# A change to a kernel

A Trainium2 kernel in raw Bass. Each change is traced through the code before it is run; then its result is given, and at the end why.

## The inputs

From the reference program:

~~~python
D_MODEL = 1024
BATCH = 1
SEQ = 256
DEPTH = 2
SSM_WIDTH = D_MODEL // 2
SSM_GROUP = 16
SSM_GROUPS = SSM_WIDTH // SSM_GROUP
SSM_STATE = 64
ATTN_WIDTH = D_MODEL - SSM_WIDTH
ATTN_HEAD_DIM = 64
ATTN_HEADS = ATTN_WIDTH // (2 * ATTN_HEAD_DIM)
IN_COLS = SSM_WIDTH + 3 * ATTN_WIDTH
D_FF = 2752
N_EXPERTS = 8
TOP_K = 2
D_FF_EXPERT = 3584
N_DENSE = (DEPTH + 1) // 2
N_MOE = DEPTH // 2
Q_BLOCK = 128
NORM_EPS = 1e-6
STEP_MIN = 1e-3
STEP_MAX = 1e-1
kernel_name = "hymba_style_s5_diffattn_moe_encoder"
~~~

The reference program's inputs, by name, type and shape:

~~~text
x: float32 [1, 256, 1024]
g_mix: float32 [2, 1024]
w_in: float32 [2, 1024, 2048]
ssm_lambda_re: float32 [2, 2, 32, 64]
ssm_lambda_im: float32 [2, 2, 32, 64]
ssm_log_step: float32 [2, 2, 32]
ssm_b_re: float32 [2, 2, 32, 64, 16]
ssm_b_im: float32 [2, 2, 32, 64, 16]
ssm_c_re: float32 [2, 2, 32, 16, 64]
ssm_c_im: float32 [2, 2, 32, 16, 64]
ssm_d: float32 [2, 512]
w_glu: float32 [2, 512, 512]
b_glu: float32 [2, 512]
g_ssm_out: float32 [2, 512]
lambda_q1: float32 [2, 64]
lambda_k1: float32 [2, 64]
lambda_q2: float32 [2, 64]
lambda_k2: float32 [2, 64]
g_subln: float32 [2, 128]
w_out: float32 [2, 1024, 1024]
g_ffn: float32 [2, 1024]
dense_w_gate: float32 [1, 1024, 2752]
dense_w_up: float32 [1, 1024, 2752]
dense_w_down: float32 [1, 2752, 1024]
w_router: float32 [1, 1024, 8]
b_router: float32 [1, 8]
moe_w_gate: float32 [1, 8, 1024, 3584]
moe_w_up: float32 [1, 8, 1024, 3584]
moe_w_down: float32 [1, 8, 3584, 1024]
g_final: float32 [1024]
~~~

## The kernel

This version passes the check below. Parts that the changes do not touch are left out, as marked.

~~~python
import math
from contextlib import ExitStack
import numpy as np
import concourse.bass as bass
from concourse import mybir
ALU = mybir.AluOpType
ACT = mybir.ActivationFunctionType
F32 = mybir.dt.float32
F32R = mybir.dt.float32r
I32 = mybir.dt.int32
U32 = mybir.dt.uint32
AX = mybir.AxisListType
P = 128
D = 1024
KT = D // P
SEQ = 256
TT = SEQ // P
DEPTH = 2
SW = 512
FT = SW // P
GROUP, STATE = 16, 64
NG = SW // GROUP
GP = NG // 2
ST = GP * 2
PAIRS = GP // 2
NCH = SEQ // 2
HEADS, HD = 4, 64
# ... lines 28 to 32 left out
RING = 6
AHEAD = 4
SKIP = 3
LENT = (2, 5)
PLACE = (0, 1, 4, 2, 3, 5)
CAP = P
EPS = 1e-6
ROUND = 1.5 * 2.0 ** 23
INV2PI = 1.0 / (2.0 * math.pi)
TWOPI = 6.283185
GELU_C = math.sqrt(2.0 / math.pi)
LINIT = [0.8 - 0.6 * math.exp(-0.3 * i) for i in range(DEPTH)]
SLOPES = [2.0 ** (-8.0 * (h + 1) / HEADS) for h in range(HEADS)]
C_ID, C_ONE, C_TRI, C_T, C_E8, C_DIST = 0, 128, 256, 384, 512, 528
# ... lines 47 to 66 stand in the diff
            work += [(f"map{h}.{m}", "A") for m in range(2)]
        elif at == T_TURN:
# ... lines 69 to 82 stand in the diff
    FIRST.setdefault(_s, _i)
RING0, RINGN = 4, 4
SCATTER = (4, 5, 7, 4)
LAST = NE - 1
NOROW = LAST * CAP
FULL = SEQ * 2 // (CAP + 1)
def unit(l, stage, k=0):
    return l * UL + FIRST[stage] + k
def emptied(u):
    who = UNITS[u % UL][1]
    return who, (u // UL) * sum(w == who for _, w in UNITS) + sum(w == who for _, w in UNITS[:u % UL + 1])
def bank(u):
    return RING0 + u % RINGN
def pieces_before(m):
    return 3 * NC_D + 3 * NC_E * m
def encoder(nc, x, consts, rows, params, bmat, cmat, dmat, wmix, wglu, wrouter, wffn, tokens, results, out):
    with ExitStack() as ctx:
# ... lines 100 to 104 left out
        ps = ctx.enter_context(nc.psum_tensor("ps", [P, 8, 512], F32))
        X = sb("X", [P, TT, D])
        hn = sb("hn", [P, TT, D])
        hT = sb("hT", [P, KT, SEQ])
        raw = sb("raw", [P, RING, PIECE])
        cst = sb("cst", [P, C_DIST])
        exact = sb("exact", [P, P + TT * SEQ], F32R)
        par = sb("par", [P, DEPTH, Q_N])
        wr = sb("wr", [P, KT, NE])
# ... lines 114 to 123 left out
        xh = sb("xh", [P, KT, SEQ], F32R)
        xl = sb("xl", [P, KT, SEQ], F32R)
        hidh = sb("hidh", [P, 2, SEQ], F32R)
        hidl = sb("hidl", [P, 2, SEQ], F32R)
        hv = sb("hv", [P, 2, HC])
        pick = sb("pick", [P, 2, TT, CAP])
        wT = sb("wT", [P, SEQ])
        ybuf = sb("ybuf", [P, D])
        scope[0].close()
        scope[0] = ctx
        bw = sb("bw", [P, PAIRS, 2, 2, P])
        cw = sb("cw", [P, 2, ST, 64])
        loc = sb("loc", [P, PAIRS, P])
        phase = sb("phase", [P, 2, SEQ])
        turns = sb("turns", [P, 2, 2, SEQ])
        trig = sb("trig", [P, 3, 3, SEQ])
# ... lines 140 to 144 left out
        uT = sb("uT", [P, FT, SEQ])
        yq = uT
        qk = sb("qk", [P, 2, HEADS, SEQ])
        mixw = sb("mixw", [P, 2, KT, 512])
        cyt = sb("cyt", [P, KT + 2 * FT, SEQ])
        half = [hT[:, 4 * k:4 * k + 4].rearrange("p f t -> p (f t)") for k in range(2)]
        lent = raw[:, PLACE[LENT[0]]:PLACE[LENT[-1]] + 1].rearrange("p b n -> p (b n)")
        def part(at, *shape):
            names = "abcd"[:len(shape)]
            sizes = dict(zip(names, shape))
            flat = lent[:, at * SEQ:at * SEQ + math.prod(shape) * SEQ]
            return flat.rearrange(f"p ({' '.join(names)} t) -> p {' '.join(names)} t", **sizes)
        ri2 = part(0, 2)
# ... lines 158 to 166 stand in the diff
        wg = qk[:].rearrange("p a (f b) t -> p (a f) (b t)", b=2)
        cat, yt, th = cyt[:, 0:KT], cyt[:, KT:KT + FT], cyt[:, KT + FT:KT + 2 * FT]
        bt = cyt[:].rearrange("p (k r) (d m) -> p k r d m", k=PAIRS, d=2)
        bth = cyt[:].rearrange("p (k r) (d a j h) -> p k r d a j h", k=PAIRS, d=2, a=2, j=2)
        ident = cst[:, C_ID:C_ID + P]
        ones = cst[:, C_ONE:C_ONE + P]
        identr, distr = exact[:, 0:P], exact[:, P:P + TT * SEQ]
        names = """in_x0 in_x1 in_cst in_par in_b in_c in_glu in_wr out_done unit_done emptied_act emptied_dve act_chain
            dve_chain sumsq rstd hn_ready small_act small_dve cw_ready phase_ready frac_ready trig_ready bu_ready
            bu_read bu_turned ri_ready scanned summed c_done gin gtanh g_ready gss_done gss_root qs_ready
            score_ready sums_ready diag_ready normed cat_ready hi_done lo_done piece_done xh_done xl_done silu_done
            hv_ready turned hid_hi hid_lo dense_added lg_done routed_exp ex_done picked weighed gathered wt_done
# ... lines 179 to 181 left out
            result_added final_gain""".split()
# ... lines 183 to 186 left out
        def chunk(l, k):
            return 6 * l + k
        def last_use(c):
            return unit(c // 6, "zu", 1) if c % 6 == 0 else unit(c // 6, f"zqkv{2 * (c % 6) - 1}")
        def mix_wait(eng, c):
            eng.wait_ge(mix_full[c % 2], 16 * (c // 2 + 1))
        class Stack:
# ... lines 194 to 202 left out
            def chunk(self, c, g):
                return self.m * NC_E + g * 2 + (self.c0 + c)
# ... lines 205 to 207 left out
            def walk(self, eng, step):
                order = [("A", 0), ("B", 0)]
                for c in range(1, self.n):
                    order += [("A", c), ("B", c), ("D", c - 1)]
                order.append(("D", self.n - 1))
# ... lines 213 to 229 left out
        def _(sp):
# ... lines 231 to 234 left out
            def mix(l, k):
                c = chunk(l, k)
                if k >= 2:
                    sp.wait_ge(s["unit_done"], last_use(c - 2) + 1)
                sp.dma_start(mixw[:, c % 2], wmix[l, k]).then_inc(mix_full[c % 2], 16)
            def glu(l):
                sp.wait_ge(s["unit_done"], unit(l, f"map{HEADS - 1}.1") + 1)
                sp.dma_start(wg, wglu[l]).then_inc(s["in_glu"], 16)
            def spread_u(l):
                sp.wait_ge(s["u_zero"], l + 1)
                sp.wait_ge(s["emptied_act"], emptied(unit(l, "zu", 1))[1])
# ... lines 246 to 255 left out
            def gather_y(l, ft):
# ... lines 257 to 260 left out
                for b in range(2):
                    for a in range(2):
                        for j in range(2):
                            at, to = 64 * a + 32 * j, 32 * (2 * b + a)
                            sp.dma_start(yq[to:to + 32, ft, j * NCH:(j + 1) * NCH],
                                         th[at:at + 32, ft, b * NCH:(b + 1) * NCH]).then_inc(s["in_yq_last" if ft == FT - 1 else "in_yq"], 16)
            def mixer(l, ahead, returned):
                mix(l, 0)
                sp.dma_start(cyt[:], bmat[l]).then_inc(s["in_b"], 16)
# ... lines 270 to 273 left out
                sp.dma_start(loc[:], dmat[l]).then_inc(s["in_d"], 16)
# ... lines 275 to 282 left out
                glu(l)
# ... lines 284 to 294 left out
            first = [((q + SKIP) % RING, q) for q in range(RING)]
            mixer(0, [f for f in first if f[0] not in LENT], [f for f in first if f[0] in LENT])
# ... lines 297 to 306 left out
            sp.dma_start(results[NOROW:NOROW + 1], rows[0:1, 2 * D:3 * D]).then_inc(s["y_out"], 16)
# ... lines 308 to 329 left out
        def _(pool):
            pool.dma_start(identr, consts[:, C_ID:C_ID + P]).then_inc(s["in_exact"], 16)
            pool.dma_start(distr, consts[:, C_DIST:C_DIST + TT * SEQ]).then_inc(s["in_exact"], 16)
            for l in range(DEPTH):
                for i in range(GP):
# ... lines 335 to 339 left out
                    nc.gpsimd.tensor_tensor(ro[:, b, 0], st[:, n % 3], trig[:, n % 3, 0:1, :].to_broadcast([P, 2, SEQ]),
# ... lines 341 to 347 left out
            pool.dma_start(ybuf[:], rows[:, 0:D]).then_inc(s["gain_in"], 16)
# ... lines 349 to 366 left out
            pool.dma_start(half[0], rows[:, D:2 * D]).then_inc(s["final_gain"], 16)
        @block.scalar
        def _(act):
            chain = [0]
            def link(ins):
                chain[0] += 1
                ins.then_inc(s["act_chain"], 1)
                act.wait_ge(s["act_chain"], chain[0])
# ... lines 375 to 378 left out
            def norm_roots(m, tokens_ready):
                act.wait_ge(s["dve_chain"], 1)
                nc.scalar.activation(col[:, 89:90], col[:, 17:18], ACT.Sqrt)
                for t in range(TT):
# ... lines 383 to 385 left out
                    nc.scalar.activation(col[:, 8 + t:9 + t], col[:, 4 + t:5 + t], ACT.Sqrt).then_inc(s["small_act"], 1)
# ... lines 387 to 391 left out
            def ffn_roots(l):
                act.wait_ge(s["frstd"], l + 1)
                nc.scalar.activation(col[:, 8:10], col[:, 4:6], ACT.Sqrt).then_inc(s["small_act"], 1)
            def norm_empty(l, stage, gain):
                for k in (1, 3):
                    full(unit(l, stage, k))
                    for j in range(2):
                        f = 2 * k + j
                        ins = nc.scalar.activation(hT[:, f, :], ps[:, bank(unit(l, stage, k)), j * 256:j * 256 + 256],
                                                   ACT.Copy, scale=par[:, l, gain + f:gain + f + 1])
                    ins.then_inc(s["emptied_act"], 1)
            def phases(l, i):
# ... lines 404 to 407 left out
                for d in range(2):
                    turn = small[:, 4, 2 * i + d:2 * i + d + 1]
                    c = slice(d * NCH, (d + 1) * NCH)
                    nc.scalar.activation(phase[:, 0, c], cst[:, C_T:C_T + NCH], ACT.Copy, scale=turn)
# ... lines 412 to 415 left out
            def nearest(l, i):
# ... lines 417 to 419 left out
                nc.scalar.activation(turns[:, i % 2], phase[:], ACT.Copy, bias=ROUND).then_inc(s["phase_ready"], 1)
# ... lines 421 to 434 left out
            def attention(l, h, at):
                if at == T_EXP:
                    if h >= 2:
                        full(unit(l, f"turn{h - 2}"))
                    for m in range(2):
                        act.wait_ge(s["score_ready"], 2 * (HEADS * l + h) + m + 1)
                        pb = ps[:, bank(unit(l, f"map{h}.{m}"))]
                        for q in range(TT):
                            c = 4 * (h % 2) + 2 * m + q
                            ins = nc.scalar.activation(S[:, h % 2, m, q], pb[:, q * SEQ:(q + 1) * SEQ], ACT.Exp,
                                                       bias=col[:, 64 + c:65 + c], scale=-SLOPES[h],
                                                       accum_out=col[:, 72 + c:73 + c])
                        ins.then_inc(s["emptied_act"], 1)
                elif at == T_DIAG:
                    act.wait_ge(s["sums_ready"], HEADS * l + h + 1)
                    if h:
                        full(unit(l, f"turn{h - 1}"))
                    for m in range(2):
                        for q in range(TT):
                            c = 80 + 4 * (h % 2) + 2 * m + q
                            ins = nc.scalar.activation(diag[:, m, q], ident, ACT.Copy, scale=col[:, c:c + 1])
                    ins.then_inc(s["diag_ready"], 1)
                elif at == T_TURN:
                    u = unit(l, f"turn{h}")
                    full(u)
                    nc.scalar.activation(AT, ps[:, bank(u)].rearrange("p (k t) -> p k t", k=TT),
                                         ACT.Copy).then_inc(s["emptied_act"], 1)
                elif at == T_OUT:
# ... lines 463 to 469 stand in the diff
                act.wait_ge(raw_full[slot], stack.loads(j, g))
                at_least(act, "piece_done", q - (RING - 1))
                nc.scalar.activation(wh[slot], raw[:, PLACE[slot]], ACT.Copy).then_inc(s["hi_done"], 1)
            def stream(stack, nt, more, hooks=None, middle=None):
                w = nt * P
                def hidden_upper(c, g):
                    act.wait_ge(s["turned"], stack.chunk(c, g) + 1)
                    nc.scalar.activation(hidh[:, :, 0:w], ps[:, 6, 0:2 * w].rearrange("p (a t) -> p a t", a=2),
                                         ACT.Copy).then_inc(s["hid_hi"], 1)
                def step(j, g, kind, c):
                    if j == 3 * stack.n - 1:
# ... lines 481 to 485 left out
                    if kind == "A" and c:
                        hidden_upper(c - 1, g)
                    if kind == "B":
                        k = stack.chunk(c, g)
# ... lines 490 to 502 left out
            for l in range(DEPTH):
# ... lines 504 to 519 left out
                for k in range(2):
                    u = unit(l, "zu", k)
                    full(u)
                    nc.scalar.activation(uT[:, 2 * k:2 * k + 2, :], ps[:, bank(u)].rearrange("p (a t) -> p a t", a=2),
                                         ACT.Copy).then_inc(s["emptied_act"], 1)
                for k in range(PAIRS):
                    u = unit(l, "bt", k)
                    full(u)
                    nc.scalar.activation(bw[:, k], ps[:, bank(u)].rearrange("p (r d m) -> p r d m", r=2, d=2),
                                         ACT.Copy).then_inc(s["emptied_act"], 1)
                phases(l, 1)
                trigs(l, 0, lambda: nearest(l, 1))
                for i in range(STEPS):
                    if i + 2 < GP:
                        phases(l, i + 2)
                        trigs(l, i + 1, lambda: nearest(l, i + 2))
# ... lines 536 to 549 stand in the diff
                            else:
# ... lines 551 to 562 stand in the diff
                            if i == HEAD_AT[h] + at:
                                attention(l, h, at)
                    if i % 4 == 1 and 1 < i < GP + 2:
                        gelu_tanh(l, i // 4 - 1)
                stack = Stack(None if l == 0 else 0)
                act.wait_ge(s["c_done"], GP * (l + 1))
                upper(stack, 0, 0)
                upper(stack, 1, 0)
                for k in range(2):
                    u = unit(l, "glu", k)
                    full(u)
                    for j in range(2):
                        f = 2 * k + j
                        ins = nc.scalar.activation(th[:, f], ps[:, bank(u), j * 256:j * 256 + 256], ACT.Tanh,
                                                   bias=col[:, 20 + f:21 + f], scale=0.25)
                    ins.then_inc(s["emptied_act"], 1)
                act.wait_ge(s["gss_done"], l + 1)
                nc.scalar.activation(col[:, 32:34], ps[:, 2, 0:TT], ACT.Sqrt, bias=col[:, 19:20],
                                     scale=1.0 / SW).then_inc(s["gss_root"], 1)
                ffn_squares(l)
                if l == 0:
                    for k in range(4):
                        u = unit(l, "fnorm", k)
                        full(u)
                        for j in range(2):
                            f = 2 * k + j
                            ins = nc.scalar.activation(xh[:, f], ps[:, bank(u), j * 256:j * 256 + 256], ACT.Copy,
# ... lines 590 to 592 left out
                    nc.scalar.activation(col[:, 90:91], col[:, 17:18], ACT.Copy).then_inc(s["emptied_act"], 2)
                else:
                    norm_empty(l, "fnorm", Q_GFFN)
# ... lines 596 to 602 left out
            def gather(m):
                act.wait_ge(s["gathered"], m + 1)
                nc.scalar.activation(xh[:, :, 0:CAP], ps[:, 4:6].rearrange("p b (a t) -> p (b a) t", a=4),
                                     ACT.Copy).then_inc(s["xh_done"], 1)
            def evict(p):
# ... lines 608 to 610 left out
                nc.scalar.activation(ybuf[:, 0:512], ps[:, 2], ACT.Copy, scale=gates[:, one(p)]).then_inc(s["acc_act"], 1)
# ... lines 612 to 616 left out
            def expert(m, prev, more):
                stack = Stack(m)
                def middle():
                    if more:
                        gather(m + 1)
                    else:
                        act.wait_ge(s["wt_done"], m - LAST + 1)
                        nc.scalar.activation(wT[:], ps[:, 7, 0:SEQ], ACT.Copy).then_inc(s["wt_ready"], 1)
                hooks = {0: lambda: evict(m - 1), 1: lambda: ship(m - 1)} if prev else None
                stream(stack, 1, more, hooks, middle)
                if not more:
                    act.wait_ge(s["piece_done"], stack.piece(3 * NC_E, 0))
                    act.wait_ge(s["y_out"], 16 * NE)
                    nc.scalar.activation(ybuf[:, 0:512], ps[:, 2], ACT.Copy).then_inc(s["acc_act"], 1)
# ... lines 631 to 650 left out
        def _(dve):
            chain = [0]
            def link(ins):
                chain[0] += 1
                ins.then_inc(s["dve_chain"], 1)
                dve.wait_ge(s["dve_chain"], chain[0])
# ... lines 657 to 666 left out
            def norm_scale(m, done="hn_ready", gain=None):
                for t in range(TT):
                    dve.wait_ge(s["sumsq"], TT * m + t + 1)
                    ts(col[:, 4 + t:5 + t], col[:, 2 * t:2 * t + 1], 1.0 / D, EPS, ALU.mult, ALU.add).then_inc(s["rstd"], 1)
                    small_act()
                    link(nc.vector.reciprocal(col[:, 6 + t:7 + t], col[:, 8 + t:9 + t]))
# ... lines 673 to 679 left out
            def ffn_scale(l):
                dve.wait_ge(s["fsumsq"], l + 1)
                ts(col[:, 4:6], col[:, 0:4:2], 1.0 / D, EPS, ALU.mult, ALU.add).then_inc(s["frstd"], 1)
                small_act()
                nc.vector.reciprocal(col[:, 6:8], col[:, 8:10]).then_inc(s["scale_ready"], 1)
                dve.wait_ge(s["scale_ready"], l + 1)
            def norm_empty(l, stage, gain):
                for k in (0, 2):
                    u = unit(l, stage, k)
                    full(u)
                    for j in range(2):
                        f = 2 * k + j
                        ins = ts(hT[:, f, :], ps[:, bank(u), j * 256:j * 256 + 256],
# ... lines 693 to 697 left out
            def scalars(l):
# ... lines 699 to 732 left out
                nc.vector.reciprocal(sm[:, 11], sm[:, 11])
# ... lines 734 to 779 left out
            def local(l):
                dve.wait_ge(s["in_d"], 16 * (l + 1))
                for d in range(2):
                    u = unit(l, f"loc{d}")
                    full(u)
                    for a in range(2):
                        at, to = 64 * a + 32 * d, 64 * a + 32 * (1 - d)
                        blk = loc[at:at + 32, :, to:to + 32]
                        got = ps[at:at + 32, bank(u)].rearrange("p (k a n) -> p k a n", a=2, n=32)[:, :, a, :]
# ... lines 789 to 795 left out
            def gelu_in(l, ft):
                dve.wait_ge(s["c_done"], GP * l + 4 * (ft + 1))
                y = ps[:, 2 + ft % 2, 0:SEQ]
# ... lines 799 to 802 left out
            def gelu_out(l, ft):
                dve.wait_ge(s["gtanh"], FT * l + ft + 1)
                stt(th[:, ft], th[:, ft], 1.0, ps[:, 2 + ft % 2, 0:SEQ], ALU.add, ALU.mult).then_inc(s["g_ready"], 1)
            def rotate_in(l, i):
# ... lines 807 to 815 left out
                tt(bu, bu, trig[:, n % 3, 0:1, :].to_broadcast([P, 2, SEQ]), ALU.mult).then_inc(s["bu_turned"], 1)
# ... lines 817 to 821 left out
            def scan(l, i):
# ... lines 823 to 826 left out
                for d in range(2):
                    decay = small[:, 16, 2 * i + d:2 * i + d + 1].to_broadcast([P, NCH])
                    for r in range(2):
                        c = r * SEQ + d * NCH
# ... lines 831 to 833 left out
            def score(l, h, m):
                u = unit(l, f"map{h}.{m}")
                full(u)
                c, least = 64 + 4 * (h % 2) + 2 * m, col[:, 34 + 2 * m:36 + 2 * m]
                at_least(dve, "score_ready", 2 * (HEADS * l + h) + m - 1)
                link(nc.vector.tensor_reduce(least, ps[:, bank(u)].rearrange("p (a t) -> p a t", a=TT), axis=AX.X, op=ALU.min))
                ts(col[:, c:c + 2], least, SLOPES[h], None, ALU.mult).then_inc(s["score_ready"], 1)
            def sums(l, h):
                c = 4 * (h % 2)
                dve.wait_ge(s["emptied_act"], emptied(unit(l, f"map{h}.1"))[1])
                link(nc.vector.reciprocal(col[:, 80 + c:84 + c], col[:, 72 + c:76 + c]))
                ts(col[:, 82 + c:84 + c], col[:, 82 + c:84 + c], col[:, 14:15], None, ALU.mult).then_inc(s["sums_ready"], 1)
# ... lines 846 to 853 stand in the diff
                    full(u)
                    if b:
                        dve.wait_ge(s["emptied_dve"], emptied(unit(l, f"atn{b - 1}.{k}"))[1])
                    xs = X[:, k // 2, (k % 2) * 512:(k % 2) * 512 + 512]
                    tt(xs, xs, ps[:, bank(u)], ALU.add).then_inc(s["emptied_dve"], 1)
            def lower(stack, j, g):
                dve.wait_ge(s["hi_done"], stack.piece(j, g) + 1)
                slot = stack.slot(j)
                tt(wl[slot], raw[:, PLACE[slot]], wh[slot].bitcast(F32), ALU.subtract).then_inc(s["lo_done"], 1)
            def stream(stack, nt, more, hooks=None, middle=None):
                w = nt * P
                def hidden_lower(c, g):
                    dve.wait_ge(s["hid_hi"], stack.chunk(c, g) + 1)
                    tt(hidl[:, :, 0:w], ps[:, 6, 0:2 * w].rearrange("p (a t) -> p a t", a=2),
                       hidh[:, :, 0:w].bitcast(F32), ALU.subtract).then_inc(s["hid_lo"], 1)
                def step(j, g, kind, c):
# ... lines 870 to 875 left out
                    if kind == "A" and c:
                        hidden_lower(c - 1, g)
                    if kind == "B":
                        k = stack.chunk(c, g)
# ... lines 880 to 889 left out
            for l in range(DEPTH):
# ... lines 891 to 902 left out
                for i in range(STEPS):
                    for h in range(HEADS):
                        if i == HEAD_AT[h] + T_SUMS:
# ... lines 906 to 914 left out
                    for h in range(HEADS):
                        if i == HEAD_AT[h] + 1:
                            score(l, h, 0)
                            score(l, h, 1)
                    for b in range(HEADS // 2):
                        if i == OMS_AT[b] + 1:
# ... lines 921 to 930 left out
                for k in range(2):
                    dve.wait_ge(s["emptied_act"], emptied(unit(l, "glu", k))[1])
# ... lines 933 to 941 left out
                link(nc.vector.reciprocal(col[:, 92:94], col[:, 32:34]))
                for k in range(4):
# ... lines 944 to 947 left out
                    stt(xs, ps[:, bank(u)], col[:, 92 + t:93 + t], xs, ALU.mult, ALU.add).then_inc(s["emptied_dve"], 1)
                if l:
                    nc.vector.memset(col[:, 61:62], 0.0).then_inc(s["mixer_done"], 1)
                    norm_empty(l, "fnorm", Q_GFFN)
                else:
                    for k in range(4):
                        u = unit(l, "fnorm", k)
                        dve.wait_ge(s["xh_part"], k + 1)
                        for j in range(2):
                            f = 2 * k + j
                            ins = stt(xl[:, f], ps[:, bank(u), j * 256:j * 256 + 256],
# ... lines 959 to 1002 left out
            link(nc.vector.reciprocal(col[:, 54:56], col[:, 42:44]))
# ... lines 1004 to 1033 left out
            def row_lists():
                at = rt[:, 6]
                link(ts(tmp, e8, -1.0, None, ALU.is_lt))
                link(ts(lg, at, float(CAP), None, ALU.is_lt))
                link(tt(tmp, tmp, lg, ALU.mult))
                link(stt(lg, e8, float(CAP), at, ALU.mult, ALU.add))
                link(ts(lg, lg, float(CAP), None, ALU.add))
                link(tt(tmp, tmp, lg, ALU.mult))
                for k, chosen in enumerate((oh0, oh1)):
# ... lines 1043 to 1080 left out
            def evict(p):
                dve.wait_ge(s["piece_done"], Stack(p).piece(3 * NC_E, 0))
                dve.wait_ge(s["y_out"], 16 * (p + 1))
                ts(ybuf[:, 512:D], ps[:, 3], gates[:, one(p)], None, ALU.mult).then_inc(s["acc_dve"], 1)
            def expert(m, e, part, prev, more):
# ... lines 1086 to 1092 left out
                def later():
# ... lines 1094 to 1098 left out
                    elif part == 0:
# ... lines 1100 to 1107 left out
                if not more:
                    dve.wait_ge(s["piece_done"], stack.piece(3 * NC_E, 0))
                    dve.wait_ge(s["y_out"], 16 * NE)
                    nc.vector.tensor_copy(ybuf[:, 512:D], ps[:, 3]).then_inc(s["acc_dve"], 1)
# ... lines 1112 to 1139 left out
        def _(pe):
            mm = nc.tensor.matmul
            def free(u):
                if u >= RINGN:
                    who, n = emptied(u - RINGN)
                    pe.wait_ge(s["emptied_act" if who == "A" else "emptied_dve"], n)
            def empty_wait(u):
                who, n = emptied(u)
                pe.wait_ge(s["emptied_act" if who == "A" else "emptied_dve"], n)
# ... lines 1149 to 1152 left out
            def turn_tokens(l, stage, rows, t):
                for k in range(4):
                    u = unit(l, stage, k)
                    if t == 0:
                        free(u)
                    for j in range(2):
                        f = 2 * k + j
                        ins = nc.tensor.transpose(ps[:, bank(u), j * 256 + t * P:j * 256 + (t + 1) * P],
# ... lines 1161 to 1163 left out
            def ht_ready(l, stage):
                empty_wait(unit(l, stage, 2))
                empty_wait(unit(l, stage, 3))
            def project(l, u, c, k):
                free(u)
                for j in range(2):
                    n = 2 * k + j
                    for f in range(KT):
                        ins = mm(ps[:, bank(u), j * 256:j * 256 + 256], mixw[:, c % 2, f, n * P:(n + 1) * P],
                                 hT[:, f, :], start=(f == 0), stop=(f == KT - 1))
                ins.then_inc(s["unit_done"], 1)
                return ins
            def turn_b(l):
                pe.wait_ge(s["lamb_ready"], l + 1)
                for k in range(PAIRS):
                    u = unit(l, "bt", k)
                    free(u)
                    for r in range(2):
                        for d in range(2):
                            at = (2 * r + d) * P
                            ins = nc.tensor.transpose(ps[:, bank(u), at:at + P], bt[:, k, r, d], ident)
                    ins.then_inc(s["unit_done"], 1)
            def bu(l, i):
# ... lines 1187 to 1190 left out
                for d in range(2):
                    u = ush[q:q + 64, k, NCH:0:-1] if d else ush[q:q + 64, k, 0:NCH]
                    for r in range(2):
                        c = r * SEQ + d * NCH
                        ins = mm(ps[:, i % 2, c:c + NCH], bw[q:q + 64, k, r, d, :], u, start=True, stop=True,
                                 tile_position=(q, 0))
                ins.then_inc(s["bu_ready"], 1)
            def local(l, d):
                u = unit(l, f"loc{d}")
                free(u)
                c = cw[:].rearrange("p r (k a d) (j n) -> p r k a d j n", a=2, d=2, j=2)
                for k in range(PAIRS):
                    for r in range(2):
                        ins = mm(ps[:, bank(u), k * 64:k * 64 + 64], bt[:, k, r, d], c[:, r, k, :, d, d, :],
                                 start=(r == 0), stop=(r == 1))
                ins.then_inc(s["unit_done"], 1)
            def outputs(l, i):
# ... lines 1208 to 1212 left out
                if i % 2 == 0:
                    mm(ps[:, 2 + ft % 2, c:c + NCH], loc[:, k, :], usw[:, k, :], start=True, stop=False)
                pe.wait_ge(s["summed"], n + 1)
                for d in range(2):
                    for r in range(2):
                        a = ro[:, i % 2, 0, r, d * NCH:(d + 1) * NCH]
                        if d:
                            a = a[:, ::-1]
                        ins = mm(ps[q:q + 64, 2 + ft % 2, c:c + NCH], cw[:, r, 2 * i + d, :], a, start=False,
                                 stop=(d == 1 and r == 1), tile_position=(0, q))
                ins.then_inc(s["c_done"], 1)
            def attention(l, stage):
                u, h = unit(l, stage), int(stage.split(".")[0][-1])
                free(u)
# ... lines 1227 to 1234 stand in the diff
                        mm(to, identr, distr[:, q * SEQ:(q + 1) * SEQ], start=(q == 0), stop=False)
                        ins = mm(to, qT[r, h, q * P:(q + 1) * P], kT[r, h, :], start=False, stop=(q == TT - 1))
                elif stage[:4] == "turn":
                    pe.wait_ge(s["diag_ready"], HEADS * l + h + 1)
                    for kt in range(TT):
                        for q in range(TT):
                            at = kt * 256 + q * P
                            for m in range(2):
# ... lines 1243 to 1256 stand in the diff
                    if h == 0 and k < 2:
                        mix_wait(pe, c)
                    pe.wait_ge(s["normed"], HEADS // 2 * l + h + 1)
                    for a in range(2):
                        f = FT + 2 * h + a
                        ins = mm(ps[:, bank(u), :], cat[:, f, t * P:(t + 1) * P], mixw[:, c % 2, f, :],
                                 start=(a == 0), stop=(a == 1))
                ins.then_inc(s["unit_done"], 1)
            def glu(l, k, fs):
                u = unit(l, "glu", k)
                if fs[0] == 0:
                    free(u)
                for f in fs:
                    for j in range(2):
                        n = 2 * k + j
                        ins = mm(ps[:, bank(u), j * 256:j * 256 + 256], wg[:, f, n * P:(n + 1) * P], yq[:, f],
                                 start=(f == 0 and j == 0), stop=(f == FT - 1 and j == 1))
                if fs[-1] == FT - 1:
                    ins.then_inc(s["unit_done"], 1)
            def output(l, k, fs):
                u = unit(l, "out", k)
                c, t = chunk(l, 4 + k % 2), k // 2
                if fs[0] == 0:
                    free(u)
                for f in fs:
                    ins = mm(ps[:, bank(u), :], cat[:, f, t * P:(t + 1) * P], mixw[:, c % 2, f, :],
# ... lines 1283 to 1300 stand in the diff
                def turn(c, g):
                    pe.wait_ge(s["hv_ready"], stack.chunk(c, g) + 1)
                    for a in range(2):
                        for t in range(nt):
                            ins = nc.tensor.transpose(ps[:, 6, (a * nt + t) * P:(a * nt + t + 1) * P],
                                                      hv[:, t, a * P:(a + 1) * P], ident)
                    ins.then_inc(s["turned"], 1)
                def step(j, g, kind, c):
                    q, slot, k = stack.piece(j, g), stack.slot(j), stack.chunk(c, g)
                    if j == 3 * stack.n - 1:
                        turn(c, g)
# ... lines 1312 to 1314 left out
                    if kind == "D":
                        pe.wait_ge(s["hid_lo"], k + 1)
                        first, last = j == 4 and isinstance(g, int) and g == 0, j == 3 * stack.n - 1
                        order = [(a, t) for a in range(2) for t in range(nt)]
                        if last and nt == TT:
                            order = [(a, t) for t in range(nt) for a in range(2)]
                        for a, t in order:
                            for i, (x2, w2) in enumerate(((hidh, wh), (hidl, wh), (hidh, wl))):
                                for n in range(2):
                                    at = a * D + n * 512
                                    ins = mm(ps[:, 2 + 2 * t + n], x2[:, a, t * P:(t + 1) * P],
                                             w2[slot][:, at:at + 512], start=first and a == 0 and i == 0, stop=last and a == 1 and i == 2)
                            if last and nt == TT and (a, t) == (1, 0):
                                ins.then_inc(s["dense_half"], 1)
                        ins.then_inc(s["piece_done"], 1)
                        if first and after_d0:
                            after_d0()
                        return
                    if kind == "A":
                        at_least(pe, "hv_ready", k if nt == TT else k - 1)
                    for t in range(nt):
                        b = t if nt == TT else c % 2
                        for f in range(4):
# ... lines 1338 to 1340 left out
                            for i, (x2, w2) in enumerate(halves):
                                ins = mm(ps[:, b], x2[:, fx, t * P:(t + 1) * P], w2[slot][:, f * 512:(f + 1) * 512],
                                         start=(fx == 0 and i == 0), stop=(fx == KT - 1 and i == 2))
                    ins.then_inc(s["piece_done"], 1)
                    if kind == "A" and c:
                        turn(c - 1, g)
                stack.walk(pe, step)
            for l in range(DEPTH):
                if l == 0:
                    pe.wait_ge(s["in_id"], 16)
                norm(l)
                ht_ready(l, "norm")
                mix_wait(pe, chunk(l, 0))
                for k in range(2):
                    project(l, unit(l, "zu", k), chunk(l, 0), k)
                turn_b(l)
                for i in range(STEPS):
                    if 0 < i < GP - 1:
# ... lines 1359 to 1365 stand in the diff
                                bu(l, 0)
                                bu(l, 1)
                        elif stage[:3] == "loc":
                            pe.wait_ge(s["cw_ready"], l + 1)
                            local(l, int(stage[3:]))
                        else:
                            attention(l, stage)
                    if i == LOCAL_AT + 1:
                        empty_wait(unit(l, "loc1"))
                        pe.wait_ge(s["in_usw"], 128 * (l + 1))
                    if 0 < i <= GP:
# ... lines 1377 to 1379 left out
                glu(l, 0, range(FT - 1))
                glu(l, 1, range(FT - 1))
                pe.wait_ge(s["in_yq_last"], 128 * (l + 1))
                for k in range(2):
                    glu(l, k, range(FT - 1, FT))
# ... lines 1385 to 1388 left out
                for t in range(TT):
                    for f in range(FT):
                        ins = mm(ps[:, 2, t:t + 1], th[:, f, t * P:(t + 1) * P], ones[:, 0:1], start=(f == 0),
# ... lines 1392 to 1395 left out
                for t in range(TT):
                    empty_wait(unit(l, "out", 2 * t + 1))
                    turn_tokens(l, "fnorm", X, t)
                if l == 0:
                    stream(Stack(None), TT)
                else:
                    ht_ready(l, "fnorm")
            pe.wait_ge(s["in_wr"], 16)
            for t in range(TT):
                for f in range(KT):
                    ins = mm(ps[:, 4, t * NE:(t + 1) * NE], hT[:, f, t * P:(t + 1) * P], wr[:, f, :],
                             start=(f == 0), stop=(f == KT - 1))
# ... lines 1408 to 1410 left out
            mm(ps[:, 5, 0:NE], tri, rt[:, 4, 0], start=True, stop=True)
            mm(ps[:, 5, NE:2 * NE], ones, rt[:, 4, 0], start=True, stop=False)
            mm(ps[:, 5, NE:2 * NE], tri, rt[:, 4, 1], start=False, stop=True)
            mm(ps[:, 5, 2 * NE:3 * NE], ones, rt[:, 4, 0], start=True, stop=False)
            mm(ps[:, 5, 2 * NE:3 * NE], ones, rt[:, 4, 1], start=False, stop=True).then_inc(s["pos_done"], 1)
            def gather_rows(m):
                pe.wait_ge(s["in_rows"], 16 * m)
                for f in range(KT):
# ... lines 1419 to 1421 left out
            def meta(m):
                pe.wait_ge(s["picked"], m + 1)
                pe.wait_ge(s["tg_ready"], 1)
                for t in range(TT):
                    ins = mm(ps[:, 7, 0:2], pick[:, 0, t], tg[:, t, m, :] if isinstance(m, int) else tg[:, t, one(m), :],
                             start=(t == 0), stop=(t == TT - 1))
                ins.then_inc(s["meta_done"], 1)
            def gather(m):
                pe.wait_ge(s["picked"], m + 1)
                for f in range(KT):
                    for t in range(TT):
                        ins = mm(ps[:, 4 + f // 4, (f % 4) * P:(f % 4 + 1) * P], hn[:, t, f * P:(f + 1) * P],
                                 pick[:, 0, t], start=(t == 0), stop=(t == TT - 1))
                ins.then_inc(s["gathered"], 1)
            def scatter(m):
# ... lines 1437 to 1439 left out
                for k in range(2 * TT):
# ... lines 1441 to 1443 left out
                    mm(ps[:, SCATTER[k]], wT[:, t * P:(t + 1) * P], ybuf[:, n * 512:(n + 1) * 512],
# ... lines 1445 to 1476 left out
def constants():
    c = np.zeros((P, C_N), np.float32)
    p = np.arange(P)
    key = np.concatenate([2 * p, 2 * p + 1])
    c[:, C_ID:C_ID + P] = np.eye(P)
    c[:, C_ONE:C_ONE + P] = 1.0
    c[:, C_TRI:C_TRI + P] = p[:, None] < p[None, :]
    for q in range(TT):
        c[:, C_DIST + q * SEQ:C_DIST + (q + 1) * SEQ] = np.abs(2 * p[:, None] + q - key[None, :])
    c[:, C_T:C_T + P] = p
    c[:, C_E8:C_E8 + 16] = np.tile(np.arange(NE) - NE, 2)
    return c
def kernel(**inputs):
    import concourse.bacc as bacc
    from concourse.bass_utils import run_bass_kernel_spmd
    a = {k: np.asarray(v) for k, v in inputs.items()}
    f32 = np.float32
    def by_feature(g, n):
        return g.reshape(DEPTH, n, P).transpose(0, 2, 1)
    def by_state(g):
        return g.reshape(DEPTH, 2, GP, 2, STATE).transpose(0, 3, 4, 2, 1).reshape(DEPTH, P, ST)
    def on_all(r):
        return np.broadcast_to(r[:, None, :], (r.shape[0], P, r.shape[1]))
    step = np.broadcast_to(a["ssm_log_step"][..., None], a["ssm_lambda_re"].shape)
    par = np.concatenate([
        by_feature(a["g_mix"], KT), by_feature(a["g_ffn"], KT), by_feature(a["ssm_d"], FT),
        by_feature(a["b_glu"], FT), by_feature(a["g_ssm_out"], FT), by_feature(a["g_subln"], 1),
        by_state(a["ssm_lambda_re"]), by_state(a["ssm_lambda_im"]), by_state(step),
        on_all(np.concatenate([a["lambda_q1"], a["lambda_k1"], a["lambda_q2"], a["lambda_k2"]], 1)),
        on_all(np.broadcast_to(a["b_router"], (DEPTH, NE)))], 2)
    rows = on_all(np.concatenate([a["g_ffn"][1], a["g_final"], np.zeros(D, f32)])[None])[0]
    bmat = np.zeros((DEPTH, 2, STATE, PAIRS, 2, 2, 2, 2, 2, GROUP), f32)
    cmat = np.zeros((DEPTH, 2, STATE, 2, PAIRS, 2, 2, 2, 2, GROUP), f32)
    for r, (b, c) in enumerate((("ssm_b_re", "ssm_c_re"), ("ssm_b_im", "ssm_c_im"))):
        b7 = a[b].reshape(DEPTH, 2, PAIRS, 2, 2, STATE, GROUP)
        c7 = a[c].reshape(DEPTH, 2, PAIRS, 2, 2, GROUP, STATE)
        for g in range(2):
            for j in range(2):
                bmat[:, g, :, :, r, :, :, j, g, :] = b7[:, :, :, :, g].transpose(0, 4, 2, 1, 3, 5)
                cmat[:, g, :, r, :, :, :, j, g, :] = c7[:, :, :, :, g].transpose(0, 5, 2, 3, 1, 4)
    bmat = bmat.reshape(DEPTH, P, KT + 2 * FT, SEQ)
    cmat = cmat.reshape(DEPTH, P, 2, ST, 64)
    dmat = np.zeros((DEPTH, 2, 2, 32, PAIRS, 2, 2, 32), f32)
    d4 = a["ssm_d"].reshape(DEPTH, PAIRS, 2, 32)
    for g in range(2):
        for j in range(2):
            for n in range(32):
                dmat[:, g, j, n, :, g, 1 - j, n] = d4[:, :, g, n]
# ... lines 1525 to 1531 stand in the diff
        n, _, dff = gate.shape
        pad = ((0, 0), (0, 0), (0, nch * HC - dff))
        gu = np.stack([np.pad(w, pad).reshape(n, 2, 4, P, nch, HC) for w in (gate, up)])
        gu = gu.transpose(1, 5, 2, 4, 3, 0, 6).reshape(n, nch, 2, P, PIECE)
        dn = np.pad(down, ((0, 0), pad[2], (0, 0))).reshape(n, nch, 2, P, D).transpose(0, 1, 3, 2, 4)
        dn = dn.reshape(n, nch, P, PIECE)
        out = [gu[:, 0, 0], gu[:, 0, 1]]
        for c in range(1, nch):
            out += [gu[:, c, 0], gu[:, c, 1], dn[:, c - 1]]
        out.append(dn[:, nch - 1])
        return np.stack(out, 1).reshape(n * 3 * nch, P, PIECE)
    wffn = np.concatenate([
        ffn(a["dense_w_gate"], a["dense_w_up"], a["dense_w_down"], NC_D),
        ffn(a["moe_w_gate"][0], a["moe_w_up"][0], a["moe_w_down"][0], NC_E)])
    arrays = {
        "x_in": a["x"][0].reshape(P, TT, D),
        "consts": constants(), "rows": rows, "params": par.transpose(1, 0, 2), "bmat": bmat, "cmat": cmat, "dmat": dmat,
        "wmix": wmix, "wglu": wglu, "wrouter": wrouter, "wffn": wffn,
    }
    arrays = {k: np.ascontiguousarray(v, dtype=f32) for k, v in arrays.items()}
    nc = bacc.Bacc("TRN2", target_bir_lowering=False, num_devices=1)
    aps = [nc.dram_tensor(k, v.shape, F32, kind="ExternalInput").ap() for k, v in arrays.items()]
    tokens = nc.dram_tensor("tokens", (SEQ, D), F32).ap()
    results = nc.dram_tensor("results", (NOROW + 1, D), F32).ap()
    out = nc.dram_tensor("y_out", (P, TT, D), F32, kind="ExternalOutput").ap()
    encoder(nc, *aps, tokens, results, out)
    got = run_bass_kernel_spmd(nc, [arrays], core_ids=[0]).results[0]["y_out"]
    return np.ascontiguousarray(got).reshape(1, SEQ, D)
~~~

## The check

Each version is built for the chip and then run in the instruction-level simulator with its race detector on. The run must end, and the outputs must be finite and agree with the reference within bounds. A version can fail by a data race, a semaphore race, a deadlock, NaN or inf, wrong values, a read of memory that it has not written, or a refusal by the build. The simulator fills memory that was never written with NaN and refuses most reads of bytes that still belong to an earlier tile.

## Change 1, to the kernel above

~~~diff
--- before.py
+++ after.py
@@ -47,20 +47,20 @@
 C_N = 1040
 Q_GMIX, Q_GFFN, Q_D, Q_BGLU, Q_GSSM, Q_GSUB, Q_LRE, Q_LIM, Q_LS, Q_LQ, Q_BR = 0, 8, 16, 20, 24, 28, 29, 61, 93, 125, 381
 Q_N = Q_BR + NE
-ZQKV_AT = (0, 1, 3, 4, 6, 8)
+ZQKV_AT = ((0, 0), (0, 0), (1, 2), (3, 4), (5, 6), (7, 7))
 LOCAL_AT = 0
-HEAD_AT = [6, 8, 10, 12]
+HEAD_AT = [3, 5, 9, 11]
 T_EXP, T_SUMS, T_DIAG, T_TURN, T_OUT = 1, 2, 3, 4, 5
 OMS_AT = [HEAD_AT[2 * b + 1] + T_OUT + 1 for b in range(HEADS // 2)]
 ATN_AT = [OMS_AT[0] + 2, OMS_AT[1] + 1]
 STEPS = max(GP + 3, ATN_AT[-1] + 3)
 def beside(i):
+    if i == 0:
+        return [("zqkv0", "A"), ("loc0", "D"), ("zqkv1/0", "A"), ("loc1", "D"), ("zqkv1/1", "")]
     work = []
-    for k, at in enumerate(ZQKV_AT):
-        if at == i:
-            work.append((f"zqkv{k}", "A"))
-            if k == 0:
-                work += [(f"loc{d}", "D") for d in range(2)]
+    for b in range(HEADS // 2):
+        if i == OMS_AT[b]:
+            work.append((f"oms{b}", "A"))
     for h in range(HEADS):
         at = i - HEAD_AT[h]
         if at == 0:
@@ -69,14 +69,19 @@
             work.append((f"turn{h}", "A"))
         elif at == T_OUT:
             work.append((f"head{h}", "A"))
+    for k, (first, last) in enumerate(ZQKV_AT):
+        if i == first == last:
+            work.append((f"zqkv{k}", "A"))
+        elif i == first:
+            work.append((f"zqkv{k}/0", "A"))
+        elif i == last:
+            work.append((f"zqkv{k}/1", ""))
     for b in range(HEADS // 2):
-        if i == OMS_AT[b]:
-            work.append((f"oms{b}", "A"))
         if 0 <= i - ATN_AT[b] < 2:
             work += [(f"atn{b}.{2 * (i - ATN_AT[b]) + k}", "D") for k in range(2)]
     return work
 UNITS = ([("norm", "D"), ("norm", "A")] * 2 + [("zu", "A")] * 2 + [("bt", "A")] * PAIRS
-         + [w for i in range(STEPS) for w in beside(i)] + [("glu", "A")] * 2 + [("out", "D")] * 4 + [("fnorm", "D"), ("fnorm", "A")] * 2)
+         + [(n.split("/")[0], who) for i in range(STEPS) for n, who in beside(i) if who] + [("glu", "A")] * 2 + [("out", "D")] * 4 + [("fnorm", "D"), ("fnorm", "A")] * 2)
 UL = len(UNITS)
 FIRST = {}
 for _i, (_s, _) in enumerate(UNITS):
@@ -158,9 +163,9 @@
         st = part(2, 3, 2)
         ro = part(8, 2, 2, 2)
         S = hn[:].rearrange("p h (m q t) -> p h m q t", m=2, q=TT)
-        AT = hT[:, 0:2]
-        diag = hT[:, 2:4].rearrange("p m (q t) -> p m q t", q=TT)
-        osq = hT[:, 4:8].rearrange("p (k a) t -> p k a t", k=2)
+        diag = bw[:, 0].rearrange("p r d m -> p (r d m)").rearrange("p (m q t) -> p m q t", m=2, q=TT)
+        AT = bw[:, 1].rearrange("p r d m -> p (r d m)").rearrange("p (k t) -> p k t", k=TT)
+        osq = cyt[:, 0:2]
         ctmp = lent.rearrange("p (r i n) -> p r i n", r=2, n=32)
         btmp = lent[:, 0:8 * SEQ].rearrange("p (r d k a h) -> p r d k a h", r=2, d=2, k=PAIRS, a=2)
         qT, kT = qk[:, 0], qk[:, 1]
@@ -463,7 +468,7 @@
                     u = unit(l, f"head{h}")
                     full(u)
                     nc.scalar.activation(cat[:, FT + h], ps[:, bank(u), 0:SEQ], ACT.Copy, scale=col[:, 15:16])
-                    nc.scalar.activation(osq[:, h // 2, h % 2], ps[:, bank(u), 0:SEQ],
+                    nc.scalar.activation(osq[:, h % 2], ps[:, bank(u), 0:SEQ],
                                          ACT.Square).then_inc(s["emptied_act"], 1)
             def upper(stack, j, g):
                 q, slot = stack.piece(j, g), stack.slot(j)
@@ -536,14 +541,14 @@
                     elif i + 1 < GP:
                         trigs(l, i + 1)
                     for k in range(6):
-                        if ZQKV_AT[k] != i - 1:
+                        if ZQKV_AT[k][1] != i - 1:
                             continue
                         u = unit(l, f"zqkv{k}")
                         full(u)
                         pb = ps[:, bank(u)]
-                        if k < 4:
-                            h = 2 * (k % 2)
-                            if k < 2:
+                        if k // 2 != 1:
+                            h = k // 4 * 2
+                            if k % 2 == 0:
                                 for a in range(2):
                                     ins = nc.scalar.activation(qT[:, h + a], pb[:, a * SEQ:(a + 1) * SEQ], ACT.Copy,
                                                                scale=-HD ** -0.5 / SLOPES[h + a])
@@ -551,12 +556,12 @@
                                 ins = nc.scalar.activation(kT[:, h:h + 2, :], pb.rearrange("p (a t) -> p a t", a=2), ACT.Copy)
                             ins.then_inc(s["emptied_act"], 1)
                         else:
-                            nc.scalar.activation(v[:, k - 4], pb, ACT.Copy).then_inc(s["emptied_act"], 1)
+                            nc.scalar.activation(v[:, k - 2], pb, ACT.Copy).then_inc(s["emptied_act"], 1)
                     if i - 1 in OMS_AT:
                         b = OMS_AT.index(i - 1)
                         u = unit(l, f"oms{b}")
                         full(u)
-                        nc.scalar.activation(osq[:, b], ps[:, bank(u)].rearrange("p (a t) -> p a t", a=2), ACT.Sqrt,
+                        nc.scalar.activation(osq, ps[:, bank(u)].rearrange("p (a t) -> p a t", a=2), ACT.Sqrt,
                                              bias=col[:, 18:19], scale=1.0 / (2 * HD)).then_inc(s["emptied_act"], 1)
                     for at in (T_EXP, T_DIAG, T_TURN, T_OUT):
                         for h in range(HEADS):
@@ -846,8 +851,8 @@
             def head_norm(l, b):
                 dve.wait_ge(s["emptied_act"], emptied(unit(l, f"oms{b}"))[1])
                 heads = cat[:, FT + 2 * b:FT + 2 * b + 2]
-                link(nc.vector.reciprocal(osq[:, b], osq[:, b]))
-                tt(heads, heads, osq[:, b], ALU.mult).then_inc(s["normed"], 1)
+                link(nc.vector.reciprocal(osq, osq))
+                tt(heads, heads, osq, ALU.mult).then_inc(s["normed"], 1)
             def attention_out(l, b, at):
                 for k in range(2 * at, 2 * at + 2):
                     u = unit(l, f"atn{b}.{k}")
@@ -1227,8 +1232,10 @@
                 if stage[:3] == "map":
                     m = int(stage[-1])
                     if h == 0:
-                        empty_wait(unit(l, "zqkv3"))
+                        empty_wait(unit(l, "zqkv1"))
                         pe.wait_ge(s["in_exact"], 32)
+                    elif h == 2:
+                        empty_wait(unit(l, "zqkv5"))
                     r = slice(HD * m, HD * m + HD)
                     for q in range(TT):
                         to = ps[:, bank(u), q * 256:q * 256 + 256]
@@ -1243,14 +1250,14 @@
                                 ins = mm(ps[:, bank(u), at:at + P], S[:, h % 2, m, q, kt * P:(kt + 1) * P], diag[:, m, q],
                                          start=(m == 0), stop=(m == 1))
                 elif stage[:4] == "head":
-                    empty_wait(unit(l, "zqkv5"))
+                    empty_wait(unit(l, "zqkv3"))
                     empty_wait(unit(l, f"turn{h}"))
                     for kt in range(TT):
                         ins = mm(ps[:, bank(u), 0:SEQ], v[:, kt, h * P:(h + 1) * P], AT[:, kt],
                                  start=(kt == 0), stop=(kt == TT - 1))
                 elif stage[:3] == "oms":
                     empty_wait(unit(l, f"head{2 * h + 1}"))
-                    ins = mm(ps[:, bank(u)], ones, osq[:, h], start=True, stop=True)
+                    ins = mm(ps[:, bank(u)], ones, osq, start=True, stop=True)
                 else:
                     k = int(stage[-1])
                     c, t = chunk(l, 4 + k % 2), k // 2
@@ -1283,18 +1290,24 @@
                              start=(f == 0), stop=(f == FT - 1))
                 if fs[-1] == FT - 1:
                     ins.then_inc(s["unit_done"], 1)
-            def zqkv(l, k):
-                u = unit(l, f"zqkv{k}")
-                if k % 2 == 0:
-                    mix_wait(pe, chunk(l, 1 + k // 2))
-                if k < 4:
-                    project(l, u, chunk(l, 1 + k // 2), k % 2)
-                else:
+            def zqkv(l, name):
+                k, parts = int(name[4]), (0, 1) if "/" not in name else (int(name[-1]),)
+                u, c = unit(l, f"zqkv{k}"), chunk(l, 1 + k // 2)
+                if 0 in parts:
+                    if k % 2 == 0:
+                        mix_wait(pe, c)
                     free(u)
-                    t = k - 4
+                for j in parts:
                     for f in range(KT):
-                        ins = mm(ps[:, bank(u), :], hT[:, f, t * P:(t + 1) * P], mixw[:, chunk(l, 3) % 2, f, :],
-                                 start=(f == 0), stop=(f == KT - 1))
+                        if k // 2 != 1:
+                            n = 2 * (k % 2) + j
+                            ins = mm(ps[:, bank(u), j * 256:j * 256 + 256], mixw[:, c % 2, f, n * P:(n + 1) * P], hT[:, f, :],
+                                     start=(f == 0), stop=(f == KT - 1))
+                        elif f // (KT // 2) == j:
+                            t = k - 2
+                            ins = mm(ps[:, bank(u), :], hT[:, f, t * P:(t + 1) * P], mixw[:, c % 2, f, :],
+                                     start=(f == 0), stop=(f == KT - 1))
+                if 1 in parts:
                     ins.then_inc(s["unit_done"], 1)
             def stream(stack, nt, after_d0=None, middle=None):
                 halves = ((xh, wh), (xl, wh), (xh, wl))
@@ -1359,7 +1372,7 @@
                         bu(l, i + 1)
                     for stage, _ in beside(i):
                         if stage[:4] == "zqkv":
-                            zqkv(l, int(stage[4:]))
+                            zqkv(l, stage)
                             if stage == "zqkv0":
                                 empty_wait(unit(l, "bt", PAIRS - 1))
                                 pe.wait_ge(s["in_ush"], 128 * (l + 1))
@@ -1525,7 +1538,8 @@
     dmat = dmat.reshape(DEPTH, P, PAIRS, P)
     def chunks(w, kt, n):
         return w.reshape(DEPTH, kt, P, n, 512).transpose(0, 3, 2, 1, 4)
-    wmix = np.concatenate([chunks(a["w_in"], KT, 4), chunks(a["w_out"], KT, 2)], 1)
+    cols = np.arange(4 * SW).reshape(8, SW // 2)[[0, 1, 2, 4, 6, 7, 3, 5]].reshape(-1)
+    wmix = np.concatenate([chunks(a["w_in"][:, :, cols], KT, 4), chunks(a["w_out"], KT, 2)], 1)
     wglu = chunks(a["w_glu"], FT, 1)[:, 0]
     wrouter = a["w_router"][0].reshape(KT, P, NE).transpose(1, 0, 2)
     def ffn(gate, up, down, nch):
~~~

### Trace

1. Hunks in order.
- `ZQKV_AT` becomes (first, last) pairs. `HEAD_AT` becomes 3, 5, 9, 11, and `OMS_AT` and `ATN_AT` move with it. `beside` gains half-unit names, with a fixed list for i = 0. `UNITS` drops names whose owner is "".
- `diag` and `AT` move from `hT` to `bw[:, 0]` and `bw[:, 1]`. `osq` moves to `cyt[:, 0:2]`, one copy for both head pairs.
- ACT: the head square, the zqkv emptying and the oms root take new indices.
- DVE: `head_norm` uses the one `osq`.
- PE: the empty_waits for map and head change, oms reads the one `osq`, and `zqkv` runs in one or two parts.
- Host: the `wmix` columns are permuted.

2. Column order. The 256-wide blocks are u 0-1, q 2-3, k 4-5, v 6-7. The permutation gives chunk 0 = u, chunk 1 = q01,k01, chunk 2 = v, chunk 3 = q23,k23. `zqkv0/1` are q,k of heads 0,1, `zqkv2/3` are v for t = 0,1, and `zqkv4/5` are q,k of heads 2,3. ACT: `h = k // 4 * 2` gives 0 for k = 0,1 and 2 for k = 4,5, and `k % 2` picks q or k. `v[:, k - 2]` gives 0,1. The values agree.

3. Unit numbers, layer 0. Before the steps stand 4 norm + 2 zu + 8 bt = 14 units. Then: zqkv0 14, loc0 15, zqkv1 16, loc1 17, zqkv2 18, map0.0 19, map0.1 20, zqkv3 21, map1.x 22-23, zqkv4 24, turn0 25, zqkv5 26, head0 27, turn1 28, map2.x 29-30, head1 31, oms0 32, map3.x 33-34, turn2 35, atn0.0/1 36-37, head2 38, atn0.2/3 39-40, turn3 41, head3 42, oms1 43, atn1 44-47. UL = 14+34+2+4+4 = 58.

4. Does ACT empty in this order? i=1: zqkv0, zqkv1. i=3: zqkv2. i=4: map0. i=5: zqkv3. i=6: map1. i=7: zqkv4, then turn0. i=8: zqkv5, head0. i=9: turn1. i=10: map2, then head1 (T_EXP precedes T_OUT). i=12: oms0, map3. i=13: turn2. i=14: head2. i=15: turn3. i=16: head3. i=18: oms1. This matches the "A" order of `UNITS`, so the `emptied` counts hold.

5. Does PE finish units in numeric order? `unit_done` is one counter, raised by one per finished unit, and users compare it with a unit number plus one. At step 0 the PE order is zqkv0, loc0, zqkv1/0, loc1, zqkv1/1. `if 1 in parts: ins.then_inc(s["unit_done"], 1)` means that zqkv1/0 raises nothing. The values:
- after zqkv0: 15
- after loc0: 16
- after zqkv1/0: still 16
- after loc1 (`ins.then_inc(s["unit_done"], 1)` in `local`): 17
- after zqkv1/1: 18

Unit 16 counts as complete at 17, which loc1 supplies while the second half of zqkv1 is still to run.

6. Who relies on 17? A printed line does: `sp.wait_ge(s["unit_done"], last_use(c - 2) + 1)`. For chunk c = 3, `last_use(1)` is `unit(l, f"zqkv{2 * 1 - 1}")` = unit zqkv1 = 16, so SP waits for 17. It then issues `sp.dma_start(mixw[:, c % 2], wmix[l, k])` into slot 1. zqkv1/1 reads `mixw[:, c % 2, f, n * P:(n + 1) * P]` with c = chunk 1, slot 1, n = 3, f = 0..7. Those eight matmuls are issued after loc1's increment. The wait does not cover them, so a DMA write meets PE reads of the same bytes. SP's order around `mix(l, 3)` is left out, so a stricter wait before it cannot be excluded from this line alone.

7. The same number on ACT. At i = 1 the loop takes every k with `ZQKV_AT[k][1] == 0`, that is 0 and 1. For zqkv1 it runs `full(u)` with u = 16, then copies all 512 columns of bank 4 into `kT`. The body of `full` is left out; the only semaphore that units raise on completion is `unit_done`, and SP's printed waits use u + 1. At 17 the columns 256:512 of bank 4 are still being written by zqkv1/1. This is a PE write against a ScalarE read in one bank and in all quadrants, which the Trainium skill's PSUM page calls a collision that hardware does not arbitrate. Matmuls complete in program order, which gives no help because zqkv1/1 stands after loc1.

8. Could another wait close it? DVE's `local` waits for loc1 as unit 17, value 18, which zqkv1/1 does supply. ACT's printed i = 1 code before the copy shows only `phases`, `trigs`, `nearest` and, for zqkv0, its `full` and its copies into `qT`. No shown line there waits for loc1 to be emptied. The insides of `trigs` and DVE's order at step 0 are left out. Two separate consumers, SP and ACT, would both need an unseen guard.

9. Other open units. zqkv2 opens at step 1 and closes at 2 with no unit between. zqkv3 (3,4) and zqkv4 (5,6) come after the maps in their lists, and steps 4 and 6 carry no other unit. zqkv5 is whole at 7. Only zqkv1 is overtaken.

10. `diag` and `AT` over `bw`. The B readers of pairs 0 and 1 are presumably bu 0..3 (the index line is left out), with bu(3) issued at PE step 2. ACT writes diag for h = 0 at i = 6, after `sums_ready`, which follows map0 at PE step 3. That is ordered through `unit_done`. `AT` follows turn0 at step 7.

11. Shared `osq`. Heads 0,1 square at i = 8,10. oms0 reads at step 11 behind `empty_wait(head1)`. The root overwrites it after `full(oms0)`, and DVE reads it last before `normed`. Head2's square at i = 14 waits for PE's head2, issued after atn0.0 at step 13, which did `pe.wait_ge(s["normed"], ...)`. That closes the reuse. The old `bt` rows there are last read by `local` at step 0.

12. Data readiness. map0 waits for zqkv1's emptying, map2 for zqkv5's, head for zqkv3's. Ring frees: map1.0 (22) needs 18, emptied at ACT i=3; zqkv5 (26) needs 22, emptied at i=6; atn0.1 (37) needs 33, emptied at i=12. No cycle appears.

13. Weighing. Layout, counts and values hold, and nothing points to a deadlock. The fault is that loc1 completes ahead of the lower-numbered zqkv1, so value 17 releases both the refill of `mixw` slot 1 and ACT's read of bank 4 too early. It recurs in layer 1. The expected first failure is an unordered access that the race detector reports.

Verdict before the run: it fails with a data race (chance of passing: 7 in 100).

### Result

The version failed with a data race.

~~~text
PsumBankConflict: PSUM bank conflict (core 0): Activation READ(ps) and the earlier PE WRITE(ps) both use PSUM bank 4, partitions 0-31, and nothing orders them: the earlier instruction is PE instruction #145 and engine Activation is only synchronized with PE instructions through #144.
Prior Instruction I-4427 :  PE Matmult out=[dt.float32@ps_set+2304:[[4096, 128], [1, 256]]] in=[dt.float32@hT_set:[[2048, 128], [1, 256]], dt.float32@mixw_set+4480:[[8192, 128], [1, 128]]] start_tensor_calc=True stop_tensor_calc=False tile_size=(128, 128) tile_position=(0, 0) 
Current Instruction I-817 : ACT Activation wait:S[unit_done]>=17 out=[dt.float32@qk_set+1024:[[2048, 128], [1, 512]]] in=[dt.float32@ps_set+2048:[[4096, 128], [1, 512]], 0, 1, 0] func=ActivationFunctionType.Copy  update:S[emptied_act]++1
~~~

## Trying a fix

Steps 5 and 7 found it: I-817 waits for `unit_done` 17 as zqkv1's, yet loc1 supplies it, so PE #145 still writes bank 4. Numbers must follow completion. Naming zqkv1's owner on its second half numbers loc1 16, zqkv1 17, curing step 6's refill too.

~~~diff
--- before.py
+++ after.py
@@ -57,5 +57,5 @@
 def beside(i):
     if i == 0:
-        return [("zqkv0", "A"), ("loc0", "D"), ("zqkv1/0", "A"), ("loc1", "D"), ("zqkv1/1", "")]
+        return [("zqkv0", "A"), ("loc0", "D"), ("zqkv1/0", ""), ("loc1", "D"), ("zqkv1/1", "A")]
     work = []
     for b in range(HEADS // 2):
~~~

ACT and SP now wait for 18, which only zqkv1/1 supplies. PE keeps its issue order. `free(17)` before zqkv1/0 needs unit 13, the last bt, which ACT empties before zqkv0. Units 20 and 21 swap whom they wait for, and both are emptied earlier anyway. UL and owner counts stay. The risk left is a second fault behind the first, in the moved `diag`, `AT` or `osq` or in left-out lines. Chance of passing: 85 in 100.

The patched version passed the check.

The run confirms that with loc1 as 16 and zqkv1 as 17 the check passes; the patched version was not run on a chip. The patch cures the fault: zqkv1's users now wait for its own last matmul. Nothing of the change is given up, loc1 still runs between the halves. By the same numbering, listing loc1 before zqkv1/0 would also serve (not run), but loses that interleaving. The cure of the `mixw` refill was not tested alone.

## Why change 1 failed

The deciding rule comes from the code: one shared count names a unit only if units finish in numeric order. Before the change `project` ran both halves and raised `unit_done` once at their end, with no other unit between the halves, so number and completion agreed.

A chip would be exposed too (not run). ACT can read unfinished keys, and by the PSUM page a TensorE write against a ScalarE read in one bank and quadrant at the same time raises `PSUM_COLLISION`, with mostly wrong data read.

The trace in hindsight. The forecast of a data race was right, by the real cause; steps 5 and 7 decided it. The result settles the doubt in step 8 for ACT: no left-out line there orders the copy behind zqkv1/1, and `full` waits for u + 1. Step 6's second fault, the early refill of `mixw` slot 1, was never reported, and SP's lines around `mix` are left out. By the printed wait the patched version lacks it, since `last_use(1) + 1` becomes 18. Step 10 guessed the readers of `bw`, as that index line is left out. The layer 1 recurrence in step 13 was not reached in the failing run.

To carry over. When work tracked by one completion counter is split and other units are placed between the halves, number each unit where it signals, not where it opens, and compare the signal order with every wait of unit number plus one.
